# A change to a kernel

A Trainium2 kernel in raw Bass for eight cores. Each change is traced through the code before it is run; then its result is given, and at the end why.

## The reference

~~~python
import jax, jax.numpy as jnp
from jax import lax
import numpy as np
D_MODEL = 1024
BATCH = 32
SEQ = 2048
DEPTH = 2
N_Q_HEADS = 8
N_KV_HEADS = 2
HEAD_DIM = 64
WINDOW = 128
ATTN_BLOCK = 128
ATTN_WIDTH = N_Q_HEADS * HEAD_DIM
KV_WIDTH = N_KV_HEADS * HEAD_DIM
CONV_WIDTH = D_MODEL - ATTN_WIDTH
CONV_KERNEL = 31
IN0_WIDTH = ATTN_WIDTH + 2 * KV_WIDTH + 2 * CONV_WIDTH
POOL_WINDOWS = (2, 4, 8, 16)
POOL_WIDTH = D_MODEL // 2
POOL_GROUP = POOL_WIDTH // len(POOL_WINDOWS)
SGU_WIDTH = D_MODEL - POOL_WIDTH
SGU_HEADS = 4
SGU_HEAD_DIM = SGU_WIDTH // SGU_HEADS
SGU_CHUNK = 128
IN1_WIDTH = POOL_WIDTH + 2 * SGU_WIDTH
D_FF = -(-(8 * D_MODEL) // (3 * 256)) * 256
N_EVEN = (DEPTH + 1) // 2
N_ODD = DEPTH // 2
EPS = 1e-5
kernel_name = "hybrid_swa_conformer_pool_sgu"
def rms_norm(x, g):
    xf = x.astype(jnp.float32)
    y = xf * lax.rsqrt(jnp.mean(xf * xf, axis=-1, keepdims=True) + EPS)
    return (y * g.astype(jnp.float32)).astype(x.dtype)
def layer_norm(x, g, b):
    xf = x.astype(jnp.float32)
    mu = jnp.mean(xf, axis=-1, keepdims=True)
    var = jnp.mean(jnp.square(xf - mu), axis=-1, keepdims=True)
    y = (xf - mu) * lax.rsqrt(var + EPS)
    return (y * g.astype(jnp.float32) + b.astype(jnp.float32)).astype(x.dtype)
def sliding_window_attention(q, k, v, sinks):
    B, S = q.shape[0], q.shape[1]
    nb = S // ATTN_BLOCK
    G = N_Q_HEADS // N_KV_HEADS
    qb = q.reshape(B, nb, ATTN_BLOCK, N_KV_HEADS, G, HEAD_DIM)
    kb = k.reshape(B, nb, ATTN_BLOCK, N_KV_HEADS, HEAD_DIM)
    vb = v.reshape(B, nb, ATTN_BLOCK, N_KV_HEADS, HEAD_DIM)
    def with_prev(t):
        prev = jnp.pad(t, ((0, 0), (1, 0), (0, 0), (0, 0), (0, 0)))[:, :-1]
        return jnp.concatenate([prev, t], axis=2)
    kw, vw = with_prev(kb), with_prev(vb)
    logits = jnp.einsum('bnqkgd,bnskd->bnkgqs', qb, kw).astype(jnp.float32) * (HEAD_DIM ** -0.5)
    qi = jnp.arange(ATTN_BLOCK)[:, None]
    r = jnp.arange(2 * ATTN_BLOCK)[None, :]
    dist = qi + ATTN_BLOCK - r
    band = (dist >= 0) & (dist < WINDOW)
    key_pos = jnp.arange(nb)[:, None, None] * ATTN_BLOCK + r[None] - ATTN_BLOCK
    mask = band[None] & (key_pos >= 0)
    logits = jnp.where(mask[None, :, None, None], logits, -jnp.inf)
    sink = sinks.astype(jnp.float32).reshape(1, 1, N_KV_HEADS, G, 1, 1)
    m = jnp.maximum(jnp.max(logits, axis=-1, keepdims=True), sink)
    p = jnp.exp(logits - m)
    probs = p / (jnp.sum(p, axis=-1, keepdims=True) + jnp.exp(sink - m))
    out = jnp.einsum('bnkgqs,bnskd->bnqkgd', probs.astype(v.dtype), vw)
    return out.reshape(B, S, ATTN_WIDTH)
def conformer_conv(c, conv_w, conv_b, ln_g, ln_b):
    a, gate = jnp.split(c, 2, axis=-1)
    h = a * jax.nn.sigmoid(gate)
    h = lax.conv_general_dilated(
        h, conv_w[:, None, :].astype(h.dtype), window_strides=(1,),
        padding=[(CONV_KERNEL - 1, 0)],
        dimension_numbers=('NWC', 'WIO', 'NWC'),
        feature_group_count=CONV_WIDTH) + conv_b
    h = layer_norm(h, ln_g, ln_b)
    return jax.nn.silu(h)
def multiscale_pool(z, w_pool, scale):
    S = z.shape[1]
    zf = z.astype(jnp.float32)
    cs = jnp.cumsum(zf, axis=1)
    t = jnp.arange(S)
    outs = []
    for g, w in enumerate(POOL_WINDOWS):
        lo, hi = g * POOL_GROUP, (g + 1) * POOL_GROUP
        c = cs[..., lo:hi]
        prev = jnp.pad(c, ((0, 0), (w, 0), (0, 0)))[:, :S]
        cnt = jnp.minimum(t + 1, w).astype(jnp.float32)[:, None]
        pooled = (c - prev) / cnt - zf[..., lo:hi]
        outs.append(jnp.einsum('bsc,cd->bsd', pooled.astype(z.dtype), w_pool[g]))
    return jnp.concatenate(outs, axis=-1) * scale
def chunked_spatial_gating(z, ln_g, ln_b, w_s, b_s):
    B, S = z.shape[0], z.shape[1]
    u, v = jnp.split(jax.nn.gelu(z), 2, axis=-1)
    v = layer_norm(v, ln_g, ln_b)
    nc = S // SGU_CHUNK
    vc = v.reshape(B, nc, SGU_CHUNK, SGU_HEADS, SGU_HEAD_DIM)
    causal = jnp.tril(jnp.ones((SGU_CHUNK, SGU_CHUNK), dtype=bool))
    w = jnp.where(causal[None], w_s, jnp.zeros_like(w_s))
    mixed = jnp.einsum('gts,bcsgh->bctgh', w, vc) + b_s.T[None, None, :, :, None]
    return u * mixed.reshape(B, S, SGU_WIDTH)
def swiglu(h, w_gate, w_up, w_down):
    return (jax.nn.silu(h @ w_gate) * (h @ w_up)) @ w_down
def setup_inputs(seed: int = 0) -> dict:
    key = jax.random.key(seed)
    ks = jax.random.split(key, 24)
    f32 = jnp.float32
    def nrm(k, shape, s):
        return jax.random.normal(k, shape, f32) * s
    def gain(k, shape):
        return 1.0 + 0.02 * jax.random.normal(k, shape, f32)
    return {
        'x': jax.random.normal(ks[0], (BATCH, SEQ, D_MODEL), f32),
        'mix_norm': gain(ks[1], (DEPTH, D_MODEL)),
        'a_w_in': nrm(ks[2], (N_EVEN, D_MODEL, IN0_WIDTH), D_MODEL ** -0.5),
        'a_b_in': nrm(ks[3], (N_EVEN, IN0_WIDTH), 0.02),
        'a_sinks': nrm(ks[4], (N_EVEN, N_Q_HEADS), 1.0),
        'a_conv_w': nrm(ks[5], (N_EVEN, CONV_KERNEL, CONV_WIDTH), CONV_KERNEL ** -0.5),
        'a_conv_b': nrm(ks[6], (N_EVEN, CONV_WIDTH), 0.02),
        'a_cln_g': gain(ks[7], (N_EVEN, CONV_WIDTH)),
        'a_cln_b': nrm(ks[8], (N_EVEN, CONV_WIDTH), 0.02),
        'a_w_out': nrm(ks[9], (N_EVEN, D_MODEL, D_MODEL), D_MODEL ** -0.5),
        'c_w_in': nrm(ks[10], (N_ODD, D_MODEL, IN1_WIDTH), D_MODEL ** -0.5),
        'c_w_pool': nrm(ks[11], (N_ODD, len(POOL_WINDOWS), POOL_GROUP, POOL_GROUP), POOL_GROUP ** -0.5),
        'c_pool_scale': gain(ks[12], (N_ODD, POOL_WIDTH)),
        'c_sln_g': gain(ks[13], (N_ODD, SGU_WIDTH)),
        'c_sln_b': nrm(ks[14], (N_ODD, SGU_WIDTH), 0.02),
        'c_w_s': nrm(ks[15], (N_ODD, SGU_HEADS, SGU_CHUNK, SGU_CHUNK), SGU_CHUNK ** -0.5),
        'c_b_s': gain(ks[16], (N_ODD, SGU_HEADS, SGU_CHUNK)),
        'c_w_out': nrm(ks[17], (N_ODD, D_MODEL, D_MODEL), D_MODEL ** -0.5),
        'ffn_norm': gain(ks[18], (DEPTH, D_MODEL)),
        'ffn_w_gate': nrm(ks[19], (DEPTH, D_MODEL, D_FF), D_MODEL ** -0.5),
        'ffn_w_up': nrm(ks[20], (DEPTH, D_MODEL, D_FF), D_MODEL ** -0.5),
        'ffn_w_down': nrm(ks[21], (DEPTH, D_FF, D_MODEL), D_FF ** -0.5),
        'final_norm': gain(ks[22], (D_MODEL,)),
    }
def reference(x, mix_norm, a_w_in, a_b_in, a_sinks, a_conv_w, a_conv_b, a_cln_g, a_cln_b, a_w_out,
              c_w_in, c_w_pool, c_pool_scale, c_sln_g, c_sln_b, c_w_s, c_b_s, c_w_out,
              ffn_norm, ffn_w_gate, ffn_w_up, ffn_w_down, final_norm):
    B, S = x.shape[0], x.shape[1]
    h = x
    for i in range(DEPTH):
        j = i // 2
        hn = rms_norm(h, mix_norm[i])
        if i % 2 == 0:
            z = hn @ a_w_in[j] + a_b_in[j]
            q = z[..., :ATTN_WIDTH].reshape(B, S, N_Q_HEADS, HEAD_DIM)
            k = z[..., ATTN_WIDTH:ATTN_WIDTH + KV_WIDTH].reshape(B, S, N_KV_HEADS, HEAD_DIM)
            v = z[..., ATTN_WIDTH + KV_WIDTH:ATTN_WIDTH + 2 * KV_WIDTH].reshape(B, S, N_KV_HEADS, HEAD_DIM)
            c = z[..., ATTN_WIDTH + 2 * KV_WIDTH:]
            attn = sliding_window_attention(q, k, v, a_sinks[j])
            conv = conformer_conv(c, a_conv_w[j], a_conv_b[j], a_cln_g[j], a_cln_b[j])
            h = h + jnp.concatenate([attn, conv], axis=-1) @ a_w_out[j]
        else:
            z = hn @ c_w_in[j]
            pool = multiscale_pool(z[..., :POOL_WIDTH], c_w_pool[j], c_pool_scale[j])
            sgu = chunked_spatial_gating(z[..., POOL_WIDTH:], c_sln_g[j], c_sln_b[j], c_w_s[j], c_b_s[j])
            h = h + jnp.concatenate([pool, sgu], axis=-1) @ c_w_out[j]
        h = h + swiglu(rms_norm(h, ffn_norm[i]), ffn_w_gate[i], ffn_w_up[i], ffn_w_down[i])
    return rms_norm(h, final_norm)
~~~

## The kernel

This version passes the check below. Parts that the changes do not touch are left out, as marked.

~~~python
import numpy as np
import concourse.bass as bass
import concourse.mybir as mybir
from concourse.bass_utils import run_bass_kernel_spmd
F32 = mybir.dt.float32
BF = mybir.dt.bfloat16
AF = mybir.ActivationFunctionType
ALU = mybir.AluOpType
AX = mybir.AxisListType
NCORES = 8
D = 1024
KD = 8
NF = 22
ST = 512
NB = 4
EPS = 1e-5
# ... lines 17 to 43 stand in the diff
    __slots__ = ("id", "stream", "emit", "deps", "sig", "cnt", "dma", "dsem", "dval", "tag", "cost", "lat", "succ",
                 "nrem", "ready", "fin", "table", "prio")
class Prog:
    STREAMS = ("pe", "act", "dve", "pool", "sp")
# ... lines 48 to 60 left out
    def _rng(ap):
# ... lines 62 to 81 left out
        S = a = L = 0
        free = [(abs(stp), cnt) for (stp, cnt) in dims[1:] if cnt > 1 and stp != 0]
# ... lines 84 to 121 left out
    def flush(self):
        buf = self.pebuf
        if not buf:
            return
        self.pebuf = []
        reads, writes, seen = [], [], set()
        for it, rd, w, c in buf:
            for lst, a in [(reads, x) for x in rd] + [(writes, w)]:
                r = self._rng(a)
                k = (lst is writes, r)
                if k not in seen:
                    seen.add(k)
                    lst.append(r)
        def emit(e, buf=buf):
            first = None
            ins = None
            for it, rd, w, c in buf:
                ins = it(e)
            return ins
        self.add("pe", emit, rr=reads, ww=writes, cost=sum(c for _, _, _, c in buf))
    def add(self, stream, emit, reads=(), writes=(), dma=False, is_out=False, cost=0.1, lat=0.0, table=None, rr=None,
# ... lines 143 to 152 left out
        op.dma = dma
# ... lines 154 to 157 left out
        op.cost = cost
# ... lines 159 to 190 left out
    def schedule(self):
# ... lines 192 to 200 left out
        free = {s: 0.0 for s in self.STREAMS}
# ... lines 202 to 264 left out
    def emit_all(self, block, sems, dsems):
# ... lines 266 to 282 left out
        def run_stream(s, eng):
            seen = {}
            for op in self.streams[s]:
# ... lines 286 to 298 left out
                for key, val in waits.items():
# ... lines 300 to 303 left out
                    eng.wait_ge(sem, val)
# ... lines 305 to 310 left out
            if s == "sp":
# ... lines 312 to 315 left out
                for (st_, di), val in fin.items():
                    eng.wait_ge(dsems[st_][di], val)
        @block.tensor
        def _(e):
            run_stream("pe", e)
        @block.scalar
        def _(e):
            run_stream("act", e)
        @block.vector
        def _(e):
            run_stream("dve", e)
        @block.gpsimd
        def _(e):
            run_stream("pool", e)
        @block.sync
        def _(e):
            run_stream("sp", e)
        self.nwaits = nwaits
def perm_q():
    idx = np.zeros(512, dtype=np.int64)
    for c in range(4):
        for half in range(2):
            for d in range(64):
                idx[c * 128 + half * 64 + d] = (half * 4 + c) * 64 + d
# ... lines 340 to 349 stand in the diff
    cst[:, K_IDENT:K_IDENT + 128] = np.eye(128, dtype=np.float32)
    qi = np.arange(128)[:, None]
    r = np.arange(256)[None, :]
    dist = qi + 128 - r
    band = (dist >= 0) & (dist < 128)
    NEG = -30000.0
    cst[:, K_MASK:K_MASK + 256] = np.where(band, 0.0, NEG)
    first = band & (r >= 128)
    cst[:, K_MASK + 256:K_MASK + 512] = np.where(first, 0.0, NEG)
    s = np.arange(128)[:, None]
    t = np.arange(128)[None, :]
    cst[:, K_TRIL:K_TRIL + 128] = (s <= t).astype(np.float32)
    for g, w in enumerate((2, 4, 8, 16)):
        cur = np.where((t - s >= 0) & (t - s < w), 1.0 / w, 0.0) - (s == t)
        prev = np.where((t + 128 - s) < w, 1.0 / w, 0.0)
        cnt = np.minimum(t + 1, w).astype(np.float64)
        fst = np.where((t - s >= 0) & (t - s < w), 1.0 / cnt, 0.0) - (s == t)
        cst[:, K_POOL + g * 128:K_POOL + (g + 1) * 128] = cur
        cst[:, K_POOL + (4 + g) * 128:K_POOL + (5 + g) * 128] = prev
# ... lines 369 to 375 stand in the diff
    return out
DNF = ((0, 8), (8, 16), (16, 22))
def slab_width(key):
# ... lines 379 to 393 stand in the diff
            blk = rows(a_w_out[:, j * 512:(j + 1) * 512])
        elif nm == "in1":
            c0 = (0, 1024, 512)[j]
            blk = rows(c_w_in[:, c0:c0 + 512])
        elif nm == "out1":
            blk = rows(c_w_out[:, j * 512:(j + 1) * 512])
        elif nm[:2] == "gu":
            l = int(nm[2])
            blk = np.concatenate([rows(wg[l][:, j * 256:(j + 1) * 256]),
                                  rows(wu[l][:, j * 256:(j + 1) * 256])], axis=2)
        else:
            l = int(nm[2])
            half, part = divmod(j, 3)
            lo, hi = DNF[part]
            blk = rows(wd[l][lo * 128:hi * 128, half * 512:(half + 1) * 512])
        n = slab_width((nm, j))
        wsrc[i, :, :n] = blk.reshape(128, n)
    return wsrc
def prep_inputs(inp, ncores, nseq):
    f = lambda a: np.ascontiguousarray(np.asarray(a, dtype=np.float32))
    x = f(inp["x"])
    pin = perm_in0()
    pq = perm_q()
    a_w_in = f(inp["a_w_in"])[0][:, pin]
    a_b_in = f(inp["a_b_in"])[0][pin]
    a_w_out = f(inp["a_w_out"])[0]
    a_w_out = np.concatenate([a_w_out[pq], a_w_out[512:]], axis=0)
    cols = np.zeros((128, NCOL), dtype=np.float32)
    colv = lambda v: np.asarray(v, dtype=np.float32).reshape(-1, 128).T
    cols[:, C_GMIX0:C_GMIX0 + 8] = colv(inp["mix_norm"][0])
    cols[:, C_GMIX1:C_GMIX1 + 8] = colv(inp["mix_norm"][1])
    cols[:, C_GFFN0:C_GFFN0 + 8] = colv(inp["ffn_norm"][0])
# ... lines 426 to 433 stand in the diff
    cols[:, C_SINK:C_SINK + 8] = np.broadcast_to(f(inp["a_sinks"])[0][None, :], (128, 8))
    cols[:, C_SLNG:C_SLNG + 4] = colv(inp["c_sln_g"][0])
    rows = f(inp["c_b_s"])[0].reshape(1, 512)
# ... lines 437 to 447 stand in the diff
    maps = []
    for c in range(ncores):
        m = dict(shared)
        m["x"] = np.ascontiguousarray(x[c * nseq:(c + 1) * nseq])
        maps.append(m)
    return maps
def build(nseq, seqlen, dbg=None):
    pg = Prog()
    nc = pg.nc
    nst_seq = seqlen // ST
# ... lines 458 to 460 left out
    dram_in = lambda name, shape: nc.dram_tensor(name, shape, F32, kind="ExternalInput").ap()
    x = dram_in("x", [nseq, seqlen, D])
    wsrc = dram_in("wsrc", [len(keys), 128, SLAB])
    cols_d = dram_in("cols", [128, NCOL])
    rows_d = dram_in("rows", [1, 512])
    bc_d = dram_in("bc", [128, NBC])
# ... lines 467 to 470 left out
    wscr = nc.dram_tensor("wscr", [len(keys), 128, SLAB], BF).ap()
    import contextlib
    es = contextlib.ExitStack()
    with es:
# ... lines 475 to 484 stand in the diff
        poolm = sb("poolm", [128, 12, 128], BF)
        wpool_b = sb("wpool_b", [128, 4, 128], BF)
        wst_b = sb("wst_b", [128, 4, 128], BF)
        col_eps = sb("col_eps", [128, 1], F32)
        col_mh = sb("col_mh", [128, 1], F32)
# ... lines 490 to 496 stand in the diff
        hnT_F = sb("hnTF", [128, NB, KD, 128], BF)
        hnT_M = sb("hnTM", [128, NB, KD, 128], BF)
        hnrow = [sb("hnr%d" % i, [128, D], BF) for i in range(2)]
        sqjF = sb("sqj", [128, 512], BF)
        actb = sb("actb", [128, NF, ST], BF)
# ... lines 502 to 508 stand in the diff
        arena = sb("arena", [128, 8 * 1024], BF)
        psum = es.enter_context(nc.psum_tensor("psum", [128, 8, 512], F32))
        sems = {s: es.enter_context(nc.semaphore("sem_" + s)) for s in Prog.STREAMS}
        dsems = {s: [es.enter_context(nc.semaphore("dsem_%s%d" % (s, i))) for i in range(NDS[s])]
                 for s in ("sp", "pool", "act")}
        block = es.enter_context(nc.Block())
        KB = 1024
        def view(t, off_b, nelem, dt):
            o = off_b // 2
            n = nelem * _esize(dt) // 2
            v = t[:, o:o + n]
            return v if dt == BF else v.bitcast(dt)
        hm_flat = hnT_M[:].rearrange("p b k t -> p (b k t)")
        ab_flat = actb[:].rearrange("p f t -> p (f t)")
        Sm = view(arena, 0, 1024, F32).rearrange("p (g s) -> p g s", s=256)
        sqjM = view(arena, 15 * KB, 512, BF)
        gl_th = view(arena, 0, 512, F32)
# ... lines 526 to 535 stand in the diff
        sgt = [view(arena, 12 * KB + i * 2 * KB, 512, F32) for i in range(2)]
        uT = catB
        cstg = view(ab_flat, 0, 1536, F32)
        wsf = view(ab_flat, 8 * KB, 512, F32).rearrange("p (g t) -> p g t", t=128)
        wpf = view(ab_flat, 10 * KB, 512, F32).rearrange("p (g t) -> p g t", t=128)
        slnb = view(ab_flat, 12 * KB, 512, F32)
# ... lines 542 to 548 stand in the diff
            for stp, c in ap.ap[1:]:
                n *= c
            return n
        def insb(ap):
            return "PSUM" not in str(ap.space).upper()
        def mm(o, lhsT, rhs, start, stop):
            n = fsz(o)
            c = max(n, 64) / 2400.0 + 0.003
            if lhsT.dtype == F32:
                c *= 4
            pg.pe(lambda e: e.matmul(o, lhsT=lhsT, rhs=rhs, start=start, stop=stop), [lhsT, rhs], o, c)
        def tr(o, in_, idn):
            pg.pe(lambda e: e.transpose(o, in_, idn), [in_, idn], o, 0.057)
        TABS = {"Tanh": ("exp", "silu", "gelu"), "Exp": ("exp",), "Silu": ("silu",), "Gelu_apprx_tanh": ("gelu",),
                "Sqrt": ("sqrt",)}
        def act(o, in_, func, bias=None, scale=None, accum=None):
            kw = {}
            rd = [in_]
            if bias is not None:
                kw["bias"] = bias
                if not isinstance(bias, float):
                    rd.append(bias)
            if scale is not None:
                kw["scale"] = scale
                if not isinstance(scale, float):
                    rd.append(scale)
            wr = [o]
            c = 0.17 + fsz(o) * 0.00083
            if accum is not None:
                kw["accum_out"] = accum
                wr.append(accum)
                c += 0.1
            tab = TABS.get(str(func).split(".")[-1], "any")
            pg.add("act", lambda e: e.activation(out=o, in_=in_, func=func, **kw), reads=rd, writes=wr, cost=c,
                   table=tab)
# ... lines 584 to 589 left out
        def tt(o, a, b, op, eng="dve"):
            c = vcost(o, [a, b], o.dtype == BF and a.dtype == BF and b.dtype == BF)
            if eng == "pool":
                c = 0.15 + fsz(o) * 0.0022
            pg.add(eng, lambda e: e.tensor_tensor(out=o, in0=a, in1=b, op=op), reads=[a, b], writes=[o], cost=c)
        def ts(o, a, s1, op0, s2=None, op1=None, eng="dve"):
            rd = [a]
            if not isinstance(s1, float):
                rd.append(s1)
            if s2 is not None and not isinstance(s2, float):
                rd.append(s2)
            c = vcost(o, [a], True)
            if eng == "pool":
                c = 0.08 + fsz(o) * 0.0023
            if op1 is None:
                pg.add(eng, lambda e: e.tensor_scalar(out=o, in0=a, scalar1=s1, scalar2=None, op0=op0),
                       reads=rd, writes=[o], cost=c)
            else:
                pg.add(eng, lambda e: e.tensor_scalar(out=o, in0=a, scalar1=s1, scalar2=s2, op0=op0, op1=op1),
                       reads=rd, writes=[o], cost=c)
        def stt(o, a, s, b, op0, op1):
            rd = [a, b]
            if not isinstance(s, float):
                rd.append(s)
            pg.add("dve", lambda e: e.scalar_tensor_tensor(out=o, in0=a, scalar=s, in1=b, op0=op0, op1=op1),
                   reads=rd, writes=[o], cost=vcost(o, [a, b], False))
        def cp(o, a, eng="dve"):
            if eng == "act":
                pg.add("act", lambda e: e.activation(out=o, in_=a, func=AF.Copy), reads=[a], writes=[o],
                       cost=0.17 + fsz(o) * 0.00083, table="any")
            else:
                c = vcost(o, [a], True) if eng == "dve" else 0.15 + fsz(o) * 0.0015
                pg.add(eng, lambda e: e.tensor_copy(out=o, in_=a), reads=[a], writes=[o], cost=c)
        def memset(o, val, eng="dve"):
            pg.add(eng, lambda e: e.memset(o, val), reads=[], writes=[o], cost=0.1 + fsz(o) * 0.0005)
        def recip(o, a):
            pg.add("dve", lambda e: e.reciprocal(out=o, in_=a), reads=[a], writes=[o], cost=0.15 + fsz(o) * 0.0064)
        def reduce_max(o, a):
            pg.add("dve", lambda e: e.tensor_reduce(out=o, in_=a, axis=AX.X, op=ALU.max), reads=[a], writes=[o],
                   cost=0.15 + fsz(a) * 0.00104)
        def dma(o, in_, q="sp", rd_track=True, is_out=False, kind="ld"):
            reads = [in_] if rd_track else []
            n = 4 if o.dtype == F32 else 2
            for stp, c in o.ap:
                n *= c
            rate = 0.085e6 if kind == "cast" else 0.29e6
            pg.add(q, lambda e: e.dma_start(out=o, in_=in_), reads=reads, writes=[o], dma=True, is_out=is_out,
                   cost=n / rate, lat=2.5)
        def col(c):
            return cols[:, c:c + 1]
        bank = lambda b: psum[:, b, :]
        bankb = lambda b: psum[:, b, :].bitcast(BF)
# ... lines 642 to 657 left out
        class Ring:
# ... lines 659 to 665 left out
            def fill(self):
# ... lines 667 to 674 left out
            def take(self, key):
                q = self.used
                assert self.seq[q] == key, (self.seq[q], key)
                assert q < self.loaded
                self.used = q + 1
                return self.buf[:, q % self.slots, :]
            def free(self):
                self.freed += 1
                self.fill()
        rF = Ring(ringF, RF)
        rM = Ring(ringM, RM)
        dma(cols[:], cols_d, rd_track=False)
        dma(cstg[:, 0:768], cst_d[:, 0:768], rd_track=False)
        for b_ in range(NB):
            dma(h[0][:, b_, :], x[0, b_ * 128:(b_ + 1) * 128, :], rd_track=False)
        dma(wsf, wst_d, rd_track=False)
# ... lines 691 to 696 stand in the diff
        cp(identb[:], cstg[:, K_IDENT:K_IDENT + 128])
# ... lines 698 to 704 stand in the diff
        memset(kT[:, 0:128], 0.0)
        memset(vtok[:, 0, :], 0.0)
# ... lines 707 to 713 stand in the diff
        cp(wpool_b[:], wpf)
        cp(poolm[:], cstg[:].rearrange("p (m t) -> p m t", t=128))
        bk0 = mbank()
        for g in range(4):
            o_ = psum[:, bk0, g * 128:(g + 1) * 128]
            mm(o_, slnb[:, g * 128:(g + 1) * 128], wsf[:, g, :], True, False)
            mm(o_, onef, rowf[:, g * 128:(g + 1) * 128], False, True)
        cp(sgb[:], bank(bk0).rearrange("p (g t) -> p g t", t=128))
        pg.flush()
        pg.frozen = set(FROZEN)
# ... lines 724 to 735 left out
        def pow_rstd(stg, b):
            pg.add("pool", lambda e, o=rstd(stg, b): e.tensor_tensor(out=o, in0=o, in1=col_mh[:], op=ALU.pow),
                   reads=[rstd(stg, b), col_mh[:]], writes=[rstd(stg, b)], cost=0.5)
# ... lines 739 to 750 left out
        def n_tr(stg, b, gcol, dst):
            bk = mbank()
            pv = bankb(bk).rearrange("p (k t) -> p k t", t=128)
# ... lines 754 to 757 left out
        MM = 216
# ... lines 759 to 766 left out
        def out_items(hh, lhs, nm, stg, gcol, dst):
            it = []
            box = {}
            def grp(half, b):
# ... lines 771 to 774 left out
                for k in range(KD):
                    mm(bank(bk), lhs(k, b), w[:, k, :], k == 0, k == KD - 1)
                resid(hh, b, half, bk, stg, False)
                if b == NB - 1:
                    rM.free()
            for half in range(2):
                for b in range(NB):
                    it.append((lambda half=half, b=b: grp(half, b), 8 * MM, 1500))
                    if half == 1 and b == 2:
                        it.append((lambda: n_scale(hh, stg, 0), 0, 0))
                    if half == 1 and b == 3:
                        it.append((lambda: n_scale(hh, stg, 1), 0, 500))
                        it.append((lambda: n_tr(stg, 0, gcol, dst), 2 * MM, 500))
            it.append((lambda: (n_scale(hh, stg, 2), n_tr(stg, 1, gcol, dst)), 2 * MM, 1500))
# ... lines 789 to 803 stand in the diff
            hh = h[ti % 3]
            hT = hnT_M
            it = []
            def stats(b):
                act(hnrow[b % 2][:], hh[:, b, :], AF.Square, scale=1.0 / 32.0, accum=ss(S_A, 0, b))
                ts(rstd(S_A, b), ss(S_A, 0, b), EPS, ALU.add)
# ... lines 810 to 820 stand in the diff
            it += norm_items(hh, S_A, C_GMIX0, hT)
            box = {}
            def take(j):
                wid = 512 if j < 3 else 256
                box["w"] = rM.take(("in0", j))[:, 0:8 * wid].rearrange("p (k c) -> p k c", c=wid)
            def chan(bk, c0):
                w = box["w"]
                for k in range(KD):
                    mm(bank(bk).rearrange("p (b t) -> p b t", t=128), w[:, k, c0:c0 + 128], hT[:, :, k, :],
# ... lines 830 to 846 stand in the diff
                for b in range(NB):
                    for k in range(KD):
# ... lines 849 to 900 stand in the diff
                mi = 1 if (first and b == 0) else 0
                mk = mask2[:, mi:mi + 1, :].broadcast_to([128, 4, 256])
                for g in range(4):
                    mm(S4[:, g, :], catA[ph:ph + 64, b, g, :], kT[ph:ph + 64, b * 128:b * 128 + 256], True, True)
                tt(Sm[:, :, :], S4[:, :, :], mk, ALU.add)
                so = small[:, p % 2, :]
                reduce_max(so[:, 0:4], Sm[:, :, :])
                stt(so[:, 4:8], so[:, 0:4], -0.125, nsink[:, kv * 4:kv * 4 + 4], ALU.mult, ALU.min)
                tt(so[:, 8:12], cols[:, C_SINK + kv * 4:C_SINK + kv * 4 + 4], so[:, 4:8], ALU.add)
            def att_E(p):
                so = small[:, p % 2, :]
                for g in range(4):
                    act(Sm[:, g, :], Sm[:, g, :], AF.Exp, bias=so[:, 4 + g:5 + g], scale=0.125,
# ... lines 914 to 917 left out
                for g in range(4):
                    ts(Pn[:, g, :], Sm[:, g, :], so[:, 20 + g:21 + g], ALU.mult)
            def att_T(p):
                PTp = bankb(B_T).rearrange("p (a g q) -> p a g q", g=4, q=128)
                for a in range(2):
                    for g in range(4):
                        tr(PTp[:, a, g, :], Pn[:, g, a * 128:(a + 1) * 128], identb[:])
                cp(PT[:], bankb(B_T).rearrange("p (a c) -> p a c", c=512), eng="act")
            def att_PV(p):
                b, kv = divmod(p, 2)
                ph = kv * 64
                for a in range(2):
                    mm(psum[ph:ph + 64, B_O, :], vtok[:, b + a, ph:ph + 64], PT[:, a, :], a == 0, a == 1)
                if kv == 1:
# ... lines 932 to 953 stand in the diff
            it += out_items(hh, lhs, "out0", S_F0, C_GFFN0, hnT_F)
            return it
        def C_items(ti):
# ... lines 957 to 962 left out
            def take(j):
                box["w"] = rM.take(("in1", j)).rearrange("p (k c) -> p k c", c=512)
            def tok(bk, b):
                for k in range(KD):
                    mm(bank(bk), hT[:, b, k, :], box["w"][:, k, :], k == 0, k == KD - 1)
# ... lines 968 to 976 left out
            def v_(b):
# ... lines 978 to 980 left out
                st6 = vsm[:, b, 0:6]
                mv = vsm[:, b, 6:8]
                sd = vsm[:, b, 8:9]
# ... lines 984 to 987 left out
                pg.add("pool", lambda e: e.tensor_tensor(out=sd, in0=sd, in1=col_mh[:], op=ALU.pow),
                       reads=[sd, col_mh[:]], writes=[sd], cost=0.5)
# ... lines 990 to 1048 left out
        def F_items(ti, l):
# ... lines 1050 to 1087 left out
            for f in range(NF):
                it.append((lambda f=f: g_(f), 8 * MM, 0))
                it.append((lambda f=f: u_(f), 8 * MM, 0))
            for half in range(2):
                for b in range(NB):
                    for part in range(2):
                        it.append((lambda half=half, b=b, part=part: d_(half, b, part), 11 * MM, 0))
            return it
        def fin_items(ti):
            hh = h[ti % 3]
            s_, st_ = divmod(ti, nst_seq)
            def fin(b):
                stt(hh[:, b, :], hh[:, b, :], rstd(S_FIN, b), gfin[:], ALU.mult, ALU.mult)
                t0 = st_ * ST + b * 128
                dma(out[s_, t0:t0 + 128, :], hh[:, b, :], q="sp", is_out=True)
            return [(lambda b=b: fin(b)) for b in range(NB)]
# ... lines 1104 to 1110 stand in the diff
            phases.append(((t_, 0), ("C", t_ - 1), t_ + 1 if t_ + 1 >= 3 else None))
            phases.append(((t_ - 1, 1), ("A", t_ + 1) if t_ + 1 < ntiles else ("C", t_), None))
        if ntiles == 1:
            phases.append((None, ("C", 0), None))
        phases.append(((ntiles - 1, 1), None, None))
        rM.seq += seqA
        for f_, m_, _ in phases:
            if f_:
                rF.seq += seqF(f_[1])
            if m_:
                rM.seq += seqA if m_[0] == "A" else seqC
        rM.fill()
# ... lines 1123 to 1143 left out
        pg.emit_all(block, sems, dsems)
    return nc, pg
_CACHE = {}
def kernel(**inputs):
    xs = np.asarray(inputs["x"])
    B, S, _ = xs.shape
# ... lines 1150 to 1157 left out
    return np.concatenate(outs, axis=0).astype(np.float32)
~~~

## The check

Each version is built for the chip and then run in the instruction-level simulator with its race detector on. The run must end, and the outputs must be finite and agree with the reference within bounds. A version can fail by a data race, a semaphore race, a deadlock, NaN or inf, wrong values, a read of memory that it has not written, or a refusal by the build. The simulator fills memory that was never written with NaN and refuses most reads of bytes that still belong to an earlier tile. The race detector takes semaphore waits and drains, with what follows from them, as order. Queue order serves between TensorE's matmuls and transposes, except in the row-tile case below; on another engine it does not order a compute instruction's write after an earlier compute instruction's read, whatever the distance. It also counts as data races, when nothing orders them, two engines on one PSUM bank and 32-partition quadrant, reads included; two matmuls from different row tiles of one tiling mode into one bank and quadrant; and two Pool instructions in which different Q7 cores both read or both write the same 16 partitions, the cores being counted from each operand's start partition. A wait on an engine's compute instruction covers its earlier compute instructions. Most reads of SBUF or PSUM bytes last written under another tensor's name are refused, padding included.

## Change 1, to the kernel above

~~~diff
--- before.py
+++ after.py
@@ -17,27 +17,27 @@
 SLAB = 4096
 RF = 5
 RM = 2
-NDIAG = 32
+NPH = 4
+NMO = 9
+NCG = 16
 LOOK = 0
 PE_MARGIN = 0.8
 NDS = {"sp": 12, "act": 4, "pool": 48}
 C_GMIX0, C_GMIX1, C_GFFN0, C_GFFN1 = 0, 8, 16, 24
 C_BIN = 32
-C_CONVW = 46
-C_CONVB = 170
-C_CLNG = 174
-C_CLNB = 178
-C_PSCALE = 182
-C_SINK = 186
-C_SLNG = 194
-NCOL = 198
+C_CLNG = 46
+C_CLNB = 50
+C_PSCALE = 54
+C_SINK = 58
+C_SLNG = 66
+NCOL = 70
 K_IDENT = 0
 K_MASK = 128
 K_TRIL = 640
 K_POOL = 768
 NCST = 768 + 1536
-B_SLNB, B_BV, B_GFIN = 0, 512, 640
-NBC = 1664
+B_SLNB, B_BV, B_GFIN, B_CONVB = 0, 512, 640, 1664
+NBC = 2176
 def _esize(dt):
     return 2 if dt == BF else 4
 class Op:
@@ -340,10 +340,11 @@
     return idx
 def perm_in0():
     pq = perm_q()
-    cols = list(pq) + list(range(512, 768))
+    cols = []
     for cc in range(4):
         cols += list(range(768 + cc * 128, 768 + (cc + 1) * 128))
         cols += list(range(1280 + cc * 128, 1280 + (cc + 1) * 128))
+    cols += list(pq) + list(range(512, 768))
     return np.array(cols, dtype=np.int64)
 def host_consts():
     cst = np.zeros((128, NCST), dtype=np.float32)
@@ -369,7 +370,7 @@
         cst[:, K_POOL + (8 + g) * 128:K_POOL + (9 + g) * 128] = fst
     return cst
 def slab_list():
-    out = [("in0", j) for j in range(4)] + [("out0", j) for j in range(2)]
+    out = [("in0", j) for j in range(4)] + [("cv", j) for j in range(5)] + [("out0", j) for j in range(2)]
     out += [("gu0", j) for j in range(11)] + [("dn0", j) for j in range(6)]
     out += [("in1", j) for j in range(3)] + [("out1", j) for j in range(2)]
     out += [("gu1", j) for j in range(11)] + [("dn1", j) for j in range(6)]
@@ -379,15 +380,33 @@
     nm, j = key
     if nm == "in0" and j == 3:
         return 8 * 256
+    if nm == "cv":
+        return min(32, NCG * NMO - 32 * j) * 128
     if nm.startswith("dn"):
         lo, hi = DNF[j % 3]
         return (hi - lo) * 512
     return SLAB
-def pack_slabs(a_w_in, a_w_out, c_w_in, c_w_out, wg, wu, wd):
+def conv_blocks(cw):
+    tp = np.zeros((128, NCG * NMO, 128), dtype=np.float32)
+    c = np.arange(32)
+    for cg in range(NCG):
+        for m in range(NMO):
+            for q in range(NPH):
+                for p in range(NPH):
+                    j = NPH * m + q - p - 2
+                    if 0 <= j <= 30:
+                        tp[q * 32 + c, cg * NMO + m, p * 32 + c] = cw[j, cg * 32:cg * 32 + 32]
+    return tp.reshape(128, -1)
+def pack_slabs(cw, a_w_in, a_w_out, c_w_in, c_w_out, wg, wu, wd):
     keys = slab_list()
     wsrc = np.zeros((len(keys), 128, SLAB), dtype=np.float32)
     rows = lambda w: w.reshape(-1, 128, w.shape[1]).transpose(1, 0, 2)
+    cvm = conv_blocks(cw)
     for i, (nm, j) in enumerate(keys):
+        if nm == "cv":
+            n = slab_width((nm, j))
+            wsrc[i, :, :n] = cvm[:, j * SLAB:j * SLAB + n]
+            continue
         if nm == "in0":
             blk = rows(a_w_in[:, j * 512:min((j + 1) * 512, 1792)])
         elif nm == "out0":
@@ -426,8 +445,6 @@
     cols[:, C_GFFN1:C_GFFN1 + 8] = colv(inp["ffn_norm"][1])
     cols[:, C_BIN:C_BIN + 14] = colv(a_b_in)
     cw = f(inp["a_conv_w"])[0]
-    cols[:, C_CONVW:C_CONVW + 124] = cw.T.reshape(4, 128, 31).transpose(1, 0, 2).reshape(128, 124)
-    cols[:, C_CONVB:C_CONVB + 4] = colv(inp["a_conv_b"][0])
     cols[:, C_CLNG:C_CLNG + 4] = colv(inp["a_cln_g"][0])
     cols[:, C_CLNB:C_CLNB + 4] = colv(inp["a_cln_b"][0])
     cols[:, C_PSCALE:C_PSCALE + 4] = colv(inp["c_pool_scale"][0])
@@ -437,11 +454,12 @@
     bc = np.zeros((128, NBC), dtype=np.float32)
     bc[:, B_SLNB:B_SLNB + 512] = np.broadcast_to(f(inp["c_sln_b"])[0][None, :], (128, 512))
     bc[:, B_BV:B_BV + 128] = np.broadcast_to(a_b_in[640:768][None, :], (128, 128))
+    bc[:, B_CONVB:B_CONVB + 512] = np.broadcast_to(f(inp["a_conv_b"])[0][None, :], (128, 512))
     bc[:, B_GFIN:B_GFIN + 1024] = np.broadcast_to(f(inp["final_norm"])[None, :], (128, 1024))
     wpool = np.ascontiguousarray(f(inp["c_w_pool"])[0].transpose(1, 0, 2))
     wst = np.ascontiguousarray(f(inp["c_w_s"])[0].transpose(2, 0, 1))
     shared = {
-        "wsrc": pack_slabs(a_w_in, a_w_out, f(inp["c_w_in"])[0], f(inp["c_w_out"])[0],
+        "wsrc": pack_slabs(f(inp["a_conv_w"])[0], a_w_in, a_w_out, f(inp["c_w_in"])[0], f(inp["c_w_out"])[0],
                            f(inp["ffn_w_gate"]), f(inp["ffn_w_up"]), f(inp["ffn_w_down"])),
         "cols": cols, "rows": rows, "bc": bc, "wpool": wpool, "wst": wst, "cst": host_consts(),
     }
@@ -475,10 +493,10 @@
         sb = lambda name, shape, dt: es.enter_context(nc.sbuf_tensor(name, shape, dt))
         cols = sb("cols_s", [128, NCOL], F32)
         nsink = sb("nsink", [128, 8], F32)
-        hbg = sb("hbg", [128, 4], F32)
+        hbg = sb("hbg", [128, 8], F32)
         identb = sb("identb", [128, 128], BF)
         mask2 = sb("mask2", [128, 2, 256], BF)
-        onesm_b = sb("onesm_b", [128, 128], BF)
+        convb = sb("convb", [128, 512], F32)
         bvb = sb("bvb", [128, 128], F32)
         gfin = sb("gfin", [128, 1024], F32)
         sgb = sb("sgb", [128, 4, 128], F32)
@@ -490,7 +508,6 @@
         stat = sb("stat", [128, 6, 16], F32)
         small = sb("small", [128, 2, 32], F32)
         vsm = sb("vsm", [128, 4, 16], F32)
-        diagbuf = sb("diagbuf", [128, NDIAG, 128], BF)
         ringF = sb("ringF", [128, RF, SLAB], BF)
         ringM = sb("ringM", [128, RM, SLAB], BF)
         h = [sb("h%d" % i, [128, NB, D], F32) for i in range(3)]
@@ -502,7 +519,8 @@
         th = [sb("th%d" % i, [128, ST], F32) for i in range(2)]
         kT = sb("kT", [128, 128 + ST], BF)
         vtok = sb("vtok", [128, 1 + NB, 128], BF)
-        glu = sb("glu", [128, 4, 30 + ST], BF)
+        G = sb("G", [128, NCG, 8 + 128], BF)
+        csm = sb("csm", [128, 48], F32)
         zprev = sb("zprev", [128, 512], BF)
         catA = sb("catA", [128, NB, 4, 128], BF)
         catB = sb("catB", [128, 4, ST], BF)
@@ -526,10 +544,9 @@
         gl_a = view(arena, 2 * KB, 512, F32)
         Pn = view(arena, 4 * KB, 1024, BF).rearrange("p (g s) -> p g s", s=256)
         PT = view(arena, 6 * KB, 1024, BF).rearrange("p (a c) -> p a c", c=512)
-        cv = view(arena, 8 * KB, 2048, F32).rearrange("p (c t) -> p c t", t=ST)
-        cvb = view(hm_flat, 0, 2048, BF).rearrange("p (c t) -> p c t", t=ST)
-        cvq = view(hm_flat, 4 * KB, 2048, BF).rearrange("p (c t) -> p c t", t=ST)
-        rst = view(hm_flat, 0, 512, F32)
+        gluS = view(arena, 4 * KB, 2048, BF).rearrange("p (c q n) -> p c q n", q=NPH, n=128)
+        cvt = view(arena, 8 * KB, 2048, F32).rearrange("p (q c) -> p q c", c=512)
+        cvn = view(hm_flat, 0, 2048, BF).rearrange("p (q c) -> p q c", c=512)
         ztok = view(arena, 0, 2048, BF).rearrange("p (b c) -> p b c", c=512)
         vg = [view(arena, 4 * KB + i * 2 * KB, 512, F32) for i in range(2)]
         vln = view(arena, 8 * KB, 2048, BF).rearrange("p (b c) -> p b c", c=512)
@@ -542,7 +559,7 @@
         rowf = view(ab_flat, 14 * KB, 512, F32)[0:1, :]
         onef = view(ab_flat, 16 * KB, 128, F32)[0:1, :]
         trilf = view(ab_flat, 17 * KB, 128, F32)
-        FROZEN = ("cols_s", "nsink", "hbg", "identb", "mask2", "onesm_b", "bvb", "gfin", "sgb", "poolm", "wpool_b",
+        FROZEN = ("cols_s", "nsink", "hbg", "identb", "mask2", "convb", "bvb", "gfin", "sgb", "poolm", "wpool_b",
                   "wst_b", "col_eps", "col_mh", "wscr")
         def fsz(ap):
             n = 1
@@ -691,6 +708,7 @@
         dma(wpf, wpool_d, rd_track=False)
         dma(slnb, bc_d[:, B_SLNB:B_SLNB + 512], rd_track=False)
         dma(bvb[:], bc_d[:, B_BV:B_BV + 128], rd_track=False)
+        dma(convb[:], bc_d[:, B_CONVB:B_CONVB + 512], rd_track=False)
         dma(gfin[:], bc_d[:, B_GFIN:B_GFIN + 1024], rd_track=False)
         dma(rowf, rows_d, rd_track=False)
         conv_to(len(keys))
@@ -698,7 +716,6 @@
         cp(mask2[:], cstg[:, K_MASK:K_MASK + 512].rearrange("p (a s) -> p a s", s=256))
         cp(trilf, cstg[:, K_TRIL:K_TRIL + 128])
         dma(cstg[:], cst_d[:, K_POOL:K_POOL + 1536], rd_track=False)
-        memset(onesm_b[:], 1.0 / 512.0)
         memset(onef, 1.0)
         memset(col_eps[:], EPS)
         memset(col_mh[:], -0.5)
@@ -707,7 +724,8 @@
         memset(zprev[:], 0.0)
         ts(nsink[:], cols[:, C_SINK:C_SINK + 8], -1.0, ALU.mult)
         for cc in range(4):
-            ts(hbg[:, cc:cc + 1], col(C_BIN + 7 + 2 * cc), 0.5, ALU.mult)
+            ts(hbg[:, cc:cc + 1], col(C_BIN + 2 * cc), 0.5, ALU.mult)
+            ts(hbg[:, 4 + cc:5 + cc], col(C_BIN + 1 + 2 * cc), 0.5, ALU.mult)
         for g in range(4):
             tt(wsf[:, g, :], wsf[:, g, :], trilf, ALU.mult)
         cp(wst_b[:], wsf)
@@ -789,15 +807,6 @@
             it.append((lambda: (n_scale(hh, stg, 3), n_tr(stg, 2, gcol, dst)), 2 * MM, 2500))
             it.append((lambda: n_tr(stg, 3, gcol, dst), 2 * MM, 1500))
             return it
-        dstate = {"i": 0}
-        def gen_diag(cc):
-            slots = []
-            for j in range(31):
-                dslot = dstate["i"] % NDIAG
-                dstate["i"] += 1
-                ts(diagbuf[:, dslot, :], identb[:], col(C_CONVW + cc * 31 + j), ALU.mult, 0.5, ALU.mult, eng="pool")
-                slots.append(dslot)
-            return slots
         def A_items(ti):
             s_, st_ = divmod(ti, nst_seq)
             first = st_ == 0
@@ -810,11 +819,11 @@
                 pow_rstd(S_A, b)
             def start():
                 if first:
-                    memset(glu[:, :, 0:30], 0.0)
+                    memset(G[:, :, 0:8], 0.0)
                 else:
                     cp(kT[:, 0:128], kT[:, ST:ST + 128], eng="pool")
                     cp(vtok[:, 0, :], vtok[:, NB, :], eng="pool")
-                    cp(glu[:, :, 0:30], glu[:, :, ST:ST + 30], eng="pool")
+                    cp(G[:, :, 0:8], G[:, :, 128:136], eng="pool")
                 for b in range(NB):
                     stats(b)
             it.append((start, 0, 4000))
@@ -830,17 +839,18 @@
                        k == 0, k == KD - 1)
             def q_(c):
                 if c == 0:
-                    take(0)
+                    take(2)
                 bk = mbank()
                 chan(bk, c * 128)
-                act(catA[:, :, c, :], bank(bk).rearrange("p (b t) -> p b t", t=128), AF.Identity, bias=col(C_BIN + c))
+                act(catA[:, :, c, :], bank(bk).rearrange("p (b t) -> p b t", t=128), AF.Identity,
+                    bias=col(C_BIN + 8 + c))
                 if c == 3:
                     rM.free()
-                    take(1)
+                    take(3)
             def k_():
                 bk = mbank()
                 chan(bk, 0)
-                act(kT[:, 128:128 + ST], bank(bk), AF.Identity, bias=col(C_BIN + 4))
+                act(kT[:, 128:128 + ST], bank(bk), AF.Identity, bias=col(C_BIN + 12))
             def v_():
                 bk = mbank()
                 w = box["w"]
@@ -849,52 +859,77 @@
                         mm(psum[:, bk, b * 128:(b + 1) * 128], hT[:, b, k, :], w[:, k, 128:256], k == 0, k == KD - 1)
                 tt(vtok[:, 1:1 + NB, :], bank(bk).rearrange("p (b c) -> p b c", c=128),
                    bvb[:].unsqueeze(1).broadcast_to([128, NB, 128]), ALU.add)
+                pg.flush()
+                rM.free()
             def ga(cc):
+                if cc in (0, 2):
+                    take(cc // 2)
                 bk = mbank()
-                chan(bk, {0: 256, 1: 0, 2: 256, 3: 0}[cc])
-                act(gl_a, bank(bk), AF.Identity, bias=col(C_BIN + 6 + 2 * cc))
+                chan(bk, (cc % 2) * 256)
+                act(gl_a, bank(bk), AF.Identity, bias=hbg[:, cc:cc + 1], scale=0.5)
             def gg(cc):
                 bk = mbank()
-                chan(bk, {0: 384, 1: 128, 2: 384, 3: 128}[cc])
-                act(gl_th, bank(bk), AF.Tanh, bias=hbg[:, cc:cc + 1], scale=0.5)
-                stt(glu[:, cc, 30:30 + ST], gl_th, 1.0, gl_a, ALU.add, ALU.mult)
-                if cc in (0, 2):
+                chan(bk, (cc % 2) * 256 + 128)
+                act(gl_th, bank(bk), AF.Tanh, bias=hbg[:, 4 + cc:5 + cc], scale=0.5)
+                stt(gluS[:, cc, :, :].rearrange("p q n -> p n q"), gl_th.rearrange("p (n q) -> p n q", q=NPH), 1.0,
+                    gl_a.rearrange("p (n q) -> p n q", q=NPH), ALU.add, ALU.mult)
+                if cc in (1, 3):
                     rM.free()
-                    take(2 if cc == 0 else 3)
                 if cc == 3:
-                    rM.free()
+                    for q in range(NPH):
+                        for i in range(4):
+                            dma(G[q * 32:q * 32 + 32, i::4, 8:136], gluS[i * 32:i * 32 + 32, :, q, :])
+            for cc in range(4):
+                it.append((lambda cc=cc: ga(cc), 8 * MM, 800))
+                it.append((lambda cc=cc: gg(cc), 8 * MM, 800))
             for c in range(4):
                 it.append((lambda c=c: q_(c), 8 * MM, 800))
             it.append((k_, 8 * MM, 800))
             it.append((v_, 9 * MM, 800))
-            for cc in range(4):
-                it.append((lambda cc=cc: ga(cc), 8 * MM, 800))
-                it.append((lambda cc=cc: gg(cc), 8 * MM, 800))
             S4 = psum[:, 3:5, :].rearrange("p a (g s) -> p (a g) s", s=256)
             B_T, B_O, B_CV = 5, 6, 7
-            dsl = {}
-            def conv(cc, part):
-                if part == 0:
-                    dsl[cc] = gen_diag(cc)
-                for j in (range(0, 16) if part == 0 else range(16, 31)):
-                    mm(bank(B_CV), diagbuf[:, dsl[cc][j], :], glu[:, cc, j:j + ST], j == 0, j == 30)
-                if part == 1:
-                    act(cv[:, cc, :], bank(B_CV), AF.Identity, bias=col(C_CONVB + cc))
-                    act(cvb[:, cc, :], bank(B_CV), AF.Identity, bias=col(C_CONVB + cc))
-                    act(cvq[:, cc, :], bank(B_CV), AF.Square, bias=col(C_CONVB + cc))
+            cbox = {}
+            def conv(cc):
+                for i in range(4):
+                    for m in range(NMO):
+                        n = (cc * 4 + i) * NMO + m
+                        if n % 32 == 0:
+                            cbox["w"] = rM.take(("cv", n // 32))
+                        mm(psum[:, B_CV, i * 128:(i + 1) * 128], G[:, cc * 4 + i, m:m + 128],
+                           cbox["w"][:, (n % 32) * 128:(n % 32) * 128 + 128], m == 0, m == NMO - 1)
+                        if n % 32 == 31 or n == NCG * NMO - 1:
+                            rM.free()
+                ov = cvt[:, :, cc * 128:(cc + 1) * 128].rearrange("n q (i c) -> n i q c", c=32)
+                bv = convb[:, cc * 128:(cc + 1) * 128].rearrange("n (i c) -> n i c", c=32)
+                tt(ov, bank(B_CV).rearrange("n (i q c) -> n i q c", q=NPH, c=32),
+                   bv.unsqueeze(2).broadcast_to([128, 4, NPH, 32]), ALU.add)
             def ln1():
-                for cc in range(4):
-                    mm(bank(B_CV), onesm_b[:], cvb[:, cc, :], cc == 0, cc == 3)
-                for cc in range(4):
-                    mm(bank(B_T), onesm_b[:], cvq[:, cc, :], cc == 0, cc == 3)
-                act(rst, bank(B_CV), AF.Square)
-                tt(rst, bank(B_T), rst, ALU.subtract)
-                act(rst, rst, AF.Sqrt, bias=col_eps[:], scale=1.0)
-                recip(rst, rst)
-            def ln2(cc):
-                tt(cv[:, cc, :], cv[:, cc, :], bank(B_CV), ALU.subtract)
-                stt(cv[:, cc, :], cv[:, cc, :], col(C_CLNG + cc), rst, ALU.mult, ALU.mult)
-                act(catB[:, cc, :], cv[:, cc, :], AF.Silu, bias=col(C_CLNB + cc))
+                for q in range(NPH):
+                    st6 = csm[:, q * 6:q * 6 + 6]
+                    mv = csm[:, 24 + q * 2:26 + q * 2]
+                    cq = cvt[:, q, :]
+                    pg.add("dve", lambda e, st6=st6, cq=cq: e.bn_stats(out=st6, in_=cq), reads=[cq], writes=[st6],
+                           cost=0.68)
+                    pg.add("dve", lambda e, st6=st6, mv=mv: e.bn_aggr(out=mv, in_=st6), reads=[st6], writes=[mv],
+                           cost=0.17)
+                    sd = csm[:, 32 + q:33 + q]
+                    ts(sd, mv[:, 1:2], EPS, ALU.add)
+                    pg.add("pool", lambda e, sd=sd: e.tensor_tensor(out=sd, in0=sd, in1=col_mh[:], op=ALU.pow),
+                           reads=[sd, col_mh[:]], writes=[sd], cost=0.5)
+            def ln2(q):
+                ts(cvn[:, q, :], cvt[:, q, :], csm[:, 24 + 2 * q:25 + 2 * q], ALU.subtract, csm[:, 32 + q:33 + q],
+                   ALU.mult)
+            def ln3(hf):
+                bk = (B_CV, B_T)[hf]
+                pv = bankb(bk).rearrange("p (c q n) -> p c q n", q=NPH, n=128)
+                for c in range(2):
+                    for q in range(NPH):
+                        cc = hf * 2 + c
+                        tr(pv[:, c, q, :], cvn[:, q, cc * 128:(cc + 1) * 128], identb[:])
+                for c in range(2):
+                    cc = hf * 2 + c
+                    act(catB[:, cc, :].rearrange("p (n q) -> p q n", q=NPH), pv[:, c, :, :], AF.Silu,
+                        bias=col(C_CLNB + cc), scale=col(C_CLNG + cc))
             def att_S(p):
                 b, kv = divmod(p, 2)
                 ph = kv * 64
@@ -932,22 +967,22 @@
                     cp(catA[:, b, :, :], bank(B_O).rearrange("p (g q) -> p g q", q=128), eng="act")
             fill = []
             for cc in range(4):
-                fill += [(lambda cc=cc: conv(cc, 0), 16 * MM, 600), (lambda cc=cc: conv(cc, 1), 15 * MM, 600)]
-            fill.append((ln1, 8 * MM, 6000))
-            for cc in range(4):
-                fill.append((lambda cc=cc: ln2(cc), 0, 1000))
+                fill.append((lambda cc=cc: conv(cc), 16 * MM, 600))
+            fill.append((ln1, 0, 6000))
+            for q in range(NPH):
+                fill.append((lambda q=q: ln2(q), 0, 1000))
+            for hf in range(2):
+                fill.append((lambda hf=hf: ln3(hf), 0, 1000))
             NP = 2 * NB
             it.append((lambda: att_S(0), 2 * MM, 1500))
             for p in range(NP):
-                for _ in range(2):
-                    if fill:
+                for _ in range(1 if p < 4 else 2):
+                    if fill and p > 0:
                         it.append(fill.pop(0))
                 it.append((lambda p=p: att_E(p), 0, 3500))
                 it.append((lambda p=p: att_T(p), 2 * MM, 0))
                 if p + 1 < NP:
                     it.append((lambda p=p: att_S(p + 1), 2 * MM, 1500))
-                if fill and p >= 4:
-                    it.append(fill.pop(0))
                 it.append((lambda p=p: att_PV(p), 2 * MM, 500))
             it += fill
             lhs = lambda k, b: catA[:, b, k, :] if k < 4 else catB[:, k - 4, b * 128:(b + 1) * 128]
@@ -1104,7 +1139,7 @@
         for t_ in range(1, ntiles):
             pass
         seqF = lambda l: [("gu%d" % l, j) for j in range(11)] + [("dn%d" % l, j) for j in range(6)]
-        seqA = [("in0", j) for j in range(4)] + [("out0", j) for j in range(2)]
+        seqA = [("in0", j) for j in range(4)] + [("cv", j) for j in range(5)] + [("out0", j) for j in range(2)]
         seqC = [("in1", j) for j in range(3)] + [("out1", j) for j in range(2)]
         phases = [((0, 0), ("A", 1) if ntiles > 1 else None, None)]
         for t_ in range(1, ntiles):
~~~

### Trace

1. The hunks in diff order.
 - Constants: `NDIAG` goes and `NPH, NMO, NCG = 4, 9, 16` arrive. `C_CONVW` and `C_CONVB` are dropped, so NCOL = 70. `B_CONVB` = 1664, NBC = 2176.
 - `perm_in0`: the four (a, gate) pairs now come first, q/k/v last.
 - `slab_list`, `slab_width`, `conv_blocks`, `pack_slabs`: five "cv" slabs.
 - `prep_inputs`: conv columns out, a `B_CONVB` row in. The `B_BV` line is context.
 - Buffers: `hbg` is 8 wide, `convb` replaces `onesm_b`, `diagbuf` is gone, `G` and `csm` replace `glu`.
 - Views: `gluS` at arena 4..8 KB, `cvt` at 8..16 KB, `cvn` at hnT_M 0..4 KB.
 - Setup: `convb` DMA, eight `hbg` columns.
 - `A_items`: `G` history; q/k/v take slabs 2 and 3; ga/gg take 0 and 1; 16 SBUF-to-SBUF DMAs; conv, ln1, ln2, ln3, of which conv and ln3 are on banks 7 and 5; new fill order.
 - `seqA`: cv slabs between in0 and out0.

2. Conv indices. `G` column 8+n' at partition q*32+c holds time 4n'+q. Output row n, phase p is time 4n+p. Column m+n is time 4(n+m-8)+q, so the tap is 30-(4n+p)+4(n+m-8)+q = 4m+q-p-2, the expression in `conv_blocks`. With m=0, q=3, p=0, j=1 and column 0 is read. With m=8, q=p, j=30. With m=8, q>p, j is 31 to 33 and is excluded as future time. Nine values of m suffice.

3. cv slabs. There are 16*9 = 144 blocks of 128 columns. Slabs 0..3 hold 32 blocks; slab 4 holds 16, width 2048. In `conv`, n=0 takes slab 0 and n=31 (cg 3, m 4) frees it. n=32 takes slab 1, n=127 frees slab 3, n=128 takes slab 4, n=143 frees it. The keys match `seqA`.

4. Does `rM.free()` inside a conv group refill a slot before its buffered matmuls are recorded? The body of `add` is not printed. `flush` empties `self.pebuf` before it calls `self.add("pe", ...)`, which fits an `add` that flushes on entry, but does not prove it. This stays open.

5. in0 slabs. Slab 0 has a0, gate0, a1, gate1. `ga(0)` takes it and `gg(1)` frees it; `ga(2)` takes slab 1 and `gg(3)` frees it. `q_(0)` takes slab 2, `q_(3)` frees it and takes slab 3, and `v_` frees that. With `wid` 256, k uses columns 0:128 and v 128:256. The weights follow the new order.

6. Column biases after the permutation. Chunk 2cc is a, 2cc+1 is gate, 8+c is q, 12 is k, 13 is v. `hbg[:, cc]` = 0.5*a bias and `hbg[:, 4+cc]` = 0.5*gate bias. `gl_a` is halved by `scale=0.5`, so (tanh+1)*a/2 equals a*sigmoid(gate). The q line uses `C_BIN + 8 + c` and k uses `C_BIN + 12`. Correct.

7. Does the v bias follow? `a_b_in = f(inp["a_b_in"])[0][pin]` is permuted, and `bc[:, B_BV:B_BV + 128]` is filled from `a_b_in[640:768]`. Before, the permutation began with 512 q columns and then 512..767 unchanged, so 640:768 was v. Now positions 0..1023 hold pairs of 256: position 512 starts a of cc=2, and 640..767 are its gate, original columns 1536..1663. The v bias sits at 1664:1792. `v_` adds `bvb`, so every v row gets the conv gate's bias instead of its own. The fault is on every tile and every schedule.

8. Size of that error. Both biases are normal with deviation 0.02, so each v channel is off by about 0.028. The probabilities sum to nearly 1, so the attention output carries the same constant offset. Through 512 rows of `a_w_out` with deviation 1/32, h is off by about 0.028*sqrt(512)/32 = 0.02 per element, on values near 1. The later blocks and final norm leave roughly one to two percent. Whether that exceeds the allowed bound is not printed.

9. glu scatter. `gluS[i*32:i*32+32, :, q, :]` is [32, 4, 128], and so is `G[q*32:q*32+32, i::4, 8:136]`. Channel cc*128+i*32+c equals (cc*4+i)*32+c. Each side changes partition only in dim 0, which the Trainium skill's DMA page requires. History copies columns 128:136 to 0:8, or zeros them on the first tile, so conv reads only written columns. Reuse of `gluS` bytes by `Pn` and `PT` goes through `pg.add` with both ranges given; the matching code is unprinted.

10. Conv PSUM. Bank 7 receives four 128-column groups one after another, each with start at m=0. The Trainium skill's PSUM page says a start clears bits over the bank, not data, and here each group ends before the next begins. The evacuating add is [128, 4, 4, 32] on all operands: one PSUM input, SBUF `convb` and an fp32 output. The layout i, phase, c matches `ov`.

11. LayerNorm. `bn_stats` runs over 512 channels per phase q. csm columns are 0..23, 24..31 and 32..35 of 48. `cvn` is 4 KB and is written after `v_` in code order. ln3 writes 2*4*128 bf16 = 2 KB, one bank, in even aligned runs. Silu takes scale and bias as per-channel columns, now on partitions, and `(n q)` restores token order in `catB`. Hf 1 shares bank 5 with `att_T`; both pass the bank as a declared operand.

12. Fill order. conv 0, 1, 2 run at p=1, 2, 3. At p=4 come conv 3 and ln1, at p=5 and 6 the four ln2, at p=7 both ln3. All precede `out_items`, so out0 is taken after cv 4.

13. Space. Removed per partition are 8192+4336+256+512 = 13296 bytes; added are 4352+192+2048+16 = 6608. No growth.

14. Weighing. The v bias error of step 7 is certain and finite. No ordering or legality fault appears in printed lines, apart from the unprinted flush of step 4. The forecast is wrong values, with real doubt because an offset near one to two percent may still fit the bound.

Verdict before the run: it gives wrong values (chance of passing: 36 in 100).

### Result

The version gave wrong values.

~~~text
output 0 (32, 2048, 1024): relative error 2.218e-02 (under 2e-2 is asked for); farthest at (8, 1176, 134): -0.19295638799667358 for -0.0649561956524849
~~~

## Trying a fix

Step 7 found this fault. The 2.218e-02 against 2e-2 fits its constant offset of v through `bvb`: `perm_in0` moved v, while `a_b_in[640:768]` stayed. The bias row must be cut from 1664:1792. The other biases, through `C_BIN` and `hbg`, already follow the new order.

~~~diff
--- before.py
+++ after.py
@@ -454,5 +454,5 @@
     bc = np.zeros((128, NBC), dtype=np.float32)
     bc[:, B_SLNB:B_SLNB + 512] = np.broadcast_to(f(inp["c_sln_b"])[0][None, :], (128, 512))
-    bc[:, B_BV:B_BV + 128] = np.broadcast_to(a_b_in[640:768][None, :], (128, 128))
+    bc[:, B_BV:B_BV + 128] = np.broadcast_to(a_b_in[1664:1792][None, :], (128, 128))
     bc[:, B_CONVB:B_CONVB + 512] = np.broadcast_to(f(inp["a_conv_b"])[0][None, :], (128, 512))
     bc[:, B_GFIN:B_GFIN + 1024] = np.broadcast_to(f(inp["final_norm"])[None, :], (128, 1024))
~~~

The permuted bias has 1792 entries: 1024 for the pairs, 512 for q, 128 for k, then v at 1664:1792, so `bvb` gets v's own bias in the same shape. No instruction, count or buffer changes, and the run already ended without a race report. The remaining risk is a smaller numeric fault hidden under the 2.218e-02, such as in the new bf16 conv and LayerNorm path; the index checks of steps 2, 6 and 11 make it unlikely. Chance of passing: 93 in 100.

The patched version passed the check.

The pass confirms the slice: the same check, failed before, now holds with one line changed, so the try is proven alone. The patch cures the fault. It adds no wait, gives up no overlap and keeps the whole change. The run does not show how much error remains, and the patched version was not run on a chip. The v bias could instead be sliced from the unpermuted row `f(inp["a_b_in"])[0]` at 640:768.

## Why change 1 failed

The deciding rule comes from the code: a hard-coded slice of a permuted vector must follow the permutation. Before the change `list(range(512, 768))` stood directly after the 512 q columns, so k and v kept their original positions and the literal was right. The array is built on the host, so a chip would receive the same wrong bias and give the same wrong result.

The trace in hindsight. The forecast was right. Step 7 decided it, with the correct ranges. Step 8's estimate recounts: 0.02 times the square root of 2 is 0.028, and 0.028*sqrt(512)/32 is 0.02. Its "one to two percent" was a guess for this offset alone. The reported figure is the total error, with the kernel's ordinary bf16 error in it, so it neither confirms nor refutes that share. The pass without the offset shows that the rest stays within the bound. The bound, which step 8 left open, was named by the message.

Step 4 rested on the left-out body of `add`, and step 9 on the unprinted range matching. The patched version keeps both places and passes, which settles them for the simulator only. Step 8's "sum to nearly 1" is loose for the first positions of a sequence, where few keys stand beside the sink; this does not change its estimate over the whole output.

To carry over. When a change reorders a host-side permutation, recompute every literal slice of the permuted arrays, including slices on unchanged lines such as the one for the v bias, and not only the column indices that the diff edits.
